# A change to a kernel

A Trainium2 kernel in raw Bass. Each change is traced through the code before it is run; then its result is given, and at the end why.

## The inputs

From the reference program:

~~~python
D_MODEL = 1024
BATCH = 1
SEQ = 512
DEPTH = 2
DEC_BATCH = 8
DEC_SEQ = 8
PAST_LEN = 4096
PAGE_SIZE = 128
D_PLE = 256
D_FF = 2816
D_HALF = D_MODEL // 2
H_A = 4
DK_A = D_HALF // H_A
DV_A = D_HALF // H_A
H_B = 4
DK_B = D_HALF // 2 // H_B
DV_B = D_HALF // H_B
GLA_RANK = 16
GLA_GATE_NORM = 16.0
H_C = 4
DK_C = D_MODEL // H_C
DV_C = 2 * D_MODEL // H_C
ROPE_THETA = 10000.0
CHUNK = 64
EPS = 1e-6
N_AB_LAYERS = (DEPTH + 1) // 2
N_RET_LAYERS = DEPTH // 2
AB_SIZES = (H_A * DK_A, H_A * DK_A, H_A * DV_A, H_A * DV_A,
            H_B * DK_B, H_B * DK_B, H_B * DV_B, GLA_RANK, H_B * DV_B)
RET_SIZES = (H_C * DK_C, H_C * DK_C, H_C * DV_C, H_C * DV_C)
kernel_name = "hgrn2_gla_retnet_macaron_step"
F32 = jnp.float32
_drawn_inputs = setup_inputs
def setup_inputs(seed: int = 0) -> dict:
    key = jax.random.key(seed)
    ks = iter(jax.random.split(key, 40))
    def nrm(shape, scale):
        return jax.random.normal(next(ks), shape, F32) * scale
    def gain(shape):
        return 1.0 + nrm(shape, 0.02)
    d_ab_in = sum(AB_SIZES)
    d_ret_in = sum(RET_SIZES)
    return {
        "x_prompt": nrm((BATCH, SEQ, D_MODEL), 1.0),
        "x_sample": nrm((DEC_BATCH, DEC_SEQ, D_MODEL), 1.0),
        "state_hgrn": nrm((N_AB_LAYERS, DEC_BATCH, H_A, DK_A, DV_A), 0.5),
        "state_gla": nrm((N_AB_LAYERS, DEC_BATCH, H_B, DK_B, DV_B), 0.5),
        "state_ret": nrm((N_RET_LAYERS, DEC_BATCH, H_C, DK_C, DV_C), 0.5),
        "p_prompt": nrm((DEPTH, BATCH, SEQ, D_PLE), 1.0),
        "p_sample": nrm((DEPTH, DEC_BATCH, DEC_SEQ, D_PLE), 1.0),
        "norm_ffn1": gain((DEPTH, D_MODEL)),
        "ffn1_w_in": nrm((DEPTH, D_MODEL, 2 * D_FF), D_MODEL ** -0.5),
        "ffn1_w_out": nrm((DEPTH, D_FF, D_MODEL), D_FF ** -0.5),
        "norm_mix": gain((DEPTH, D_MODEL)),
        "ab_w_in": nrm((N_AB_LAYERS, D_MODEL, d_ab_in), D_MODEL ** -0.5),
        "ab_w_gk2": nrm((N_AB_LAYERS, GLA_RANK, H_B * DK_B), GLA_RANK ** -0.5),
        "ab_b_gk": nrm((N_AB_LAYERS, H_B * DK_B), 0.1),
        "hgrn_lb_logits": nrm((N_AB_LAYERS + 1, H_A * DK_A), 0.5),
        "ab_gn_hgrn": gain((N_AB_LAYERS, DV_A)),
        "ab_gn_gla": gain((N_AB_LAYERS, DV_B)),
        "ab_w_out": nrm((N_AB_LAYERS, H_A * DV_A + H_B * DV_B, D_MODEL), D_MODEL ** -0.5),
        "ret_w_in": nrm((N_RET_LAYERS, D_MODEL, d_ret_in), D_MODEL ** -0.5),
        "ret_gn": gain((N_RET_LAYERS, DV_C)),
        "ret_w_out": nrm((N_RET_LAYERS, H_C * DV_C, D_MODEL), (H_C * DV_C) ** -0.5),
        "norm_ffn2": gain((DEPTH, D_MODEL)),
        "ffn2_w_in": nrm((DEPTH, D_MODEL, 2 * D_FF), D_MODEL ** -0.5),
        "ffn2_w_out": nrm((DEPTH, D_FF, D_MODEL), D_FF ** -0.5),
        "norm_ple": gain((DEPTH, D_MODEL)),
        "ple_w_gate": nrm((DEPTH, D_MODEL, D_MODEL), D_MODEL ** -0.5),
        "ple_w_proj": nrm((DEPTH, D_PLE, D_MODEL), D_PLE ** -0.5),
        "norm_final": gain((D_MODEL,)),
    }
def setup_inputs(seed=0):
    import zlib
    import numpy as np
    out = dict(_drawn_inputs(seed))
    spreads = {}
    factors = {'norm_ffn1': 3.616,
     'ab_gn_hgrn': 20.274,
     'ab_gn_gla': 20.114,
     'ret_gn': 61.032,
     'norm_ffn2': 5.853,
     'norm_ple': 64.0,
     'norm_final': 9.657}
    for name, (base, spread) in spreads.items():
        noise = np.random.default_rng([zlib.crc32(name.encode()), seed]).standard_normal(out[name].shape)
        drawn = base * np.exp(spread * noise) if base else spread * noise
        out[name] = __import__('jax').numpy.asarray(drawn.astype(out[name].dtype))
    for name, factor in factors.items():
        out[name] = (out[name] * factor).astype(out[name].dtype)
    return out
~~~

## The kernel

This version passes the check below. Parts that the changes do not touch are left out, as marked.

~~~python
import numpy as np
import concourse.bass as bass
import concourse.mybir as mybir
F32 = mybir.dt.float32
F32R = mybir.dt.float32r
I32 = mybir.dt.int32
ALU = mybir.AluOpType
ACT = mybir.ActivationFunctionType
P = 128
D = 1024
NB = D // P
TP, TS = 512, 64
T = TP + TS
TH = T // 2
NBAT, LS = 8, 8
# ... lines 16 to 40 left out
N_UNITS = NTILE - HEAD // 2 + 3 * NB // 2
def in_order(steps):
    at = {}
# ... lines 44 to 54 left out
LIFT_ORDER = in_order(((1, 3), (0, 2), (-1, 1), (0, 7), (-1, 5), (0, 4), (-1, 6)))
# ... lines 56 to 64 left out
def reached(order, w, q):
    f, k = divmod(w.v, N_UNITS)
    return f * len(order) + order[k, q]
H = 4
CH = TP // P
BATCHES = (0, 4, 1, 5, 2, 6, 3, 7)
# ... lines 71 to 79 left out
def early(eng, n):
    return n if isinstance(n, int) else eng.to_reg(n)
class Lin:
    def __init__(self, c, k=0, i=None, start=0):
        if i is None or isinstance(i, int):
            c, k = c + k * (i or 0), 0
        self.c, self.k, self.i, self.start = c, k, i, start
    def __add__(self, n):
        return Lin(self.c + n, self.k, self.i, self.start)
    def div(self, d):
        assert self.k % d == 0
        return Lin(self.c // d, self.k // d, self.i, self.start)
    def mod(self, d):
        assert self.k % d == 0
        return self.c % d
    def lowest(self):
        return self.c + self.k * self.start
    def value(self):
        return self.c if not self.k else self.i * self.k + self.c
FROM_ONE = ("taken0", "taken1", "o_done", "oss", "orms", "ot", "omixl", "kl", "turned_out",
            "hid_low", "rkv", "rmix", "rnew", "ratt", "rturned_out")
def count(name, n):
    n = n if isinstance(n, Lin) else Lin(n)
    assert n.lowest() >= 0 and (not n.k or n.lowest() > 0 or name in FROM_ONE), name
    return (n + 1 if name in FROM_ONE else n).value()
def two(ap):
    return ap.rearrange("p (a b) -> p a b", a=2)
def build(nc, d, out):
    at = [16512]
    def sb(name, cols, dt=F32, where=None):
        n = int(np.prod(cols)) * 4
        if where is None:
            where = at[0]
            at[0] = (where + n + 31) // 32 * 32
        return nc.alloc_sbuf_tensor_at(name, [P] + list(cols), dt, offset=where)
# ... lines 115 to 130 left out
    ones = sb("ones", [P])
# ... lines 132 to 142 left out
    spare = at[0] + 4 * T * 4
    hid = [sb("hid_high", [8, T], F32R), sb("hid_low", [8, T], F32R)]
    free = at[0]
    at[0] = free - 2 * 8 * T * 4
# ... lines 147 to 157 left out
    hb = sb("ff_hidden", [2, 4, TH], where=rms_at)
    highs = sb("ff_blocks_b", [21, TH], F32R, where=xh_at)
    snap_a = sb("ff_snap_a", [TH], where=xh_at + 21 * TH * 4)
    snap_z = sb("ff_snap_z", [TH], where=xh_at + 22 * TH * 4)
    snap_u = sb("ff_snap_u", [2, TH], where=xh_at + 23 * TH * 4)
    hsum = sb("ff_hidden_sums", [4, TH], where=xh_at + 25 * TH * 4)
# ... lines 164 to 167 left out
    def slot(unit, q, low):
        first = unit.n % 2
# ... lines 170 to 176 left out
    def bank(unit, q):
        b = XBANK if q == 2 else (ZBANK if q in (3, 5) else WBANK)[unit.v % 2]
        return ps[:, b, 0:TH]
    at[0] = free
# ... lines 181 to 186 left out
    at[0] = free
# ... lines 188 to 204 left out
    S0 = sb("S0", [NBAT, P])
    Sn = sb("Sn", [NBAT, P])
    vm = sb("vm", [2, NBAT, P])
# ... lines 208 to 214 left out
    at[0] = free
# ... lines 216 to 218 left out
    so = sb("so", [2, 4 * P], where=free + 2 * T * 4)
    kdm = sb("kdm", [4, 2 * P], where=sq_at)
# ... lines 221 to 227 left out
    qd = sb("qd", [2, TS + 32])
# ... lines 229 to 237 stand in the diff
    Ds = ctab[0:TS, TP:TP + TS]
# ... lines 239 to 247 left out
    def S(name):
        if name not in sems:
            sems[name] = nc.alloc_semaphore(name)
        return sems[name]
# ... lines 252 to 275 left out
    def landed(n):
        r, c = n.mod(NRAW), n.c
        halves = sum(1 for k in paired if k < c and k % NRAW == r)
        return f"landed{r}", count(f"landed{r}", Lin(16 * (c // NRAW + 1 - halves), 16 * n.k // NRAW, n.i))
# ... lines 280 to 287 left out
    def product_done(eng, w, q):
        eng.wait_ge(S("product"), reached(PE_ORDER, w, q))
    def lo_ready(eng, w, q):
        if q in (3, 4):
            eng.wait_ge(S("lo_made"), w.n + (2 if q == 3 else 1))
        else:
            eng.wait_ge(S("w_low"), reached(SPLIT_ORDER, w, q))
# ... lines 295 to 330 left out
    def ready_k(eng, ns, u, i):
        u = u + -2
        if ns == 1:
            eng.wait_ge(S("k_ready"), count("k_ready", Lin(1, 1, i, 1)))
        else:
            eng.wait_ge(S(f"taken{u.mod(2)}"), count(f"taken{u.mod(2)}", u.div(2) + 1))
    def ready_q(eng, ns, u, i):
        u = u + -2
        if ns == 1:
            eng.wait_ge(S("q_ready"), count("q_ready", Lin(1, 1, i, 1)))
# ... lines 341 to 348 left out
    def _(sp):
# ... lines 350 to 366 left out
        def unit_pieces(w, before):
# ... lines 368 to 374 left out
            sp.wait_ge(S("sum"), reached(SUM_ORDER, before, 3))
            half_piece(w, 0, 0)
            lo_ready(sp, before, 2)
            sp.wait_ge(S("sum"), reached(SUM_ORDER, before, 4))
# ... lines 379 to 402 left out
    def _(pe):
# ... lines 404 to 414 left out
        def unit(n, u, rhs, K, w0=0, before=None, between=None, ks=None):
# ... lines 416 to 419 left out
            if before is None and between is None:
                product(s, w0, rhs, K, slot).then_inc(S("unit"), 1)
                return
            for k in ks or range(K):
# ... lines 424 to 432 left out
                if k == K - 1:
                    last.then_inc(S("unit"), 1)
# ... lines 435 to 446 left out
        def gated_group(ns, n, u, i, pair, previous_norm, following=True):
# ... lines 448 to 489 left out
            def free_turn():
                reached = early(pe, count("turned_out", G("turned_out", turn[0])))
                pe.wait_ge(S("ones"), 1)
                pe.wait_ge(S("turned_out"), reached)
# ... lines 494 to 526 left out
            def outputs(s):
# ... lines 528 to 541 left out
                if s:
                    last.then_inc(S("own_tokens"), 1)
                    pe.wait_ge(S("own_tokens"), count("own_tokens", pair + 1))
# ... lines 545 to 571 left out
            def put_in(k):
                def run(q):
                    for step in between.get((k, q), ()):
                        step()
                return run
            for k in range(2 * ns + (2 if following else 0)):
                unit(n + k, u + k, xin, NB, between=put_in(k))
            if not following:
                for k in range(2 * ns, 2 * ns + 2):
                    unit(n + k, u + k, hin, NB, ks=range(NB - 2), between=put_in(k), before=mixed)
                    put_in(k)(3)
                head_norm(ns, i, pair, 1)
                for block in (NB - 2, NB - 1):
                    for k in range(2 * ns, 2 * ns + 2):
                        unit(n + k, u + k, hin, NB, ks=[block], before=mixed)
        def mixed(k):
            pe.wait_ge(S("omixl"), count("omixl", k + 1))
        def head_norm(ns, i, pair, s):
            pe.wait_ge(S("osq"), count("osq", group_count("osq", ns, i, pair, s + 1)))
            for a in range(2):
                last = nc.tensor.matmul(ps[:, 4 + a, 0:TH], lhsT=ones[:, :],
                                        rhs=hsq[max(s, 0)][:, a * TH:(a + 1) * TH], start=True, stop=True)
            last.then_inc(S("oss"), 1)
        def retention_head(n, u, i, before_last=False, last_head=False):
            R = lambda k, per: Lin(k, per, i)
            def turn_k(kk):
                pe.wait_ge(S("rturned_out"), count("rturned_out", R(kk, 6)))
                if kk == 0:
                    pe.wait_ge(S("rot_k0"), count("rot_k0", R(1, 1)))
                    pe.wait_ge(S("rot_k1"), count("rot_k1", R(1, 1)))
                for c in range(CH):
                    nc.tensor.transpose(ps[:, 7, c * P:(c + 1) * P], rk[:, kk, c * P:(c + 1) * P], ident[:, :])
                nc.tensor.transpose(ps[0:TS, 6, 0:P], rk[:, kk, TP:T], ident[:, :]).then_inc(S("rturned"), 1)
# ... lines 605 to 610 left out
            def scores(j):
# ... lines 612 to 615 left out
                for kk in range(2):
                    if j < 4:
                        last = nc.tensor.matmul(ps[:, 4 + j % 2, 0:TP - P * j], lhsT=rk[:, kk, P * j:P * j + P],
                                                rhs=rq[:, kk, P * j:TP], start=(kk == 0), stop=(kk == 1))
                    else:
                        last = nc.tensor.matmul(ps[0:TS, 6, 0:TS], lhsT=rk[:, kk, TP:T], rhs=rq[:, kk, TP:T],
                                                start=(kk == 0), stop=(kk == 1))
                last.then_inc(S("rscores"), 1)
# ... lines 624 to 634 left out
            def prompt_state(kk):
                pe.wait_ge(S("ro_out"), count("ro_out", R(3 + kk, 5)))
                for j in range(CH):
                    last = nc.tensor.matmul(ps[:, 4 + kk, :], lhsT=kd[:, j, kk * P:(kk + 1) * P], rhs=rvt[:, j, :],
                                            start=(j == 0), stop=(j == CH - 1))
                last.then_inc(S("rstate"), 1)
            def old_states(r):
                if r == 0:
                    pe.wait_ge(S("qd"), count("qd", R(1, 1)))
                    pe.wait_ge(S("qd_pad"), 1)
# ... lines 645 to 657 stand in the diff
                pe.wait_ge(S("rnew"), count("rnew", R(8, 16)))
                for vb in range(4):
                    nc.tensor.matmul(ps[:, 6, vb * TS:(vb + 1) * TS], lhsT=rvt[0:TS, CH, vb * P:(vb + 1) * P],
                                     rhs=ratts[0:TS, :], start=(vb == 0), stop=True, skip_group_check=True)
            def place_old(r):
                pe.wait_ge(S("sel_in"), 16)
                pe.wait_ge(S("rold_out"), count("rold_out", R(r + 1, 2)))
                for vb in range(4):
                    last = nc.tensor.matmul(ps[:, 6, vb * TS:(vb + 1) * TS], lhsT=so[:, r, vb * P:(vb + 1) * P],
                                            rhs=place[:, r, :], start=False, stop=(r == 1), skip_group_check=True)
                if r:
                    last.then_inc(S("ro_done"), 1)
            def new_states(q, kk):
                j = 2 * q + kk
                if j == 0:
                    pe.wait_ge(S("kdm"), count("kdm", R(1, 1)))
                    pe.wait_ge(S("ratt"), count("ratt", R(5, 5)))
                    pe.wait_ge(S("rold_out"), count("rold_out", R(1, 2)))
                elif j == 4:
                    pe.wait_ge(S("ro_out"), count("ro_out", R(5, 5)))
                    pe.wait_ge(S("rold_out"), count("rold_out", R(2, 2)))
                else:
                    pe.wait_ge(S("rnew"), count("rnew", R(2 * j, 16)))
                for a in range(2):
                    rows = slice(32 * a, 32 * a + 32)
                    last = nc.tensor.matmul(ps[:, 6 + a, :], lhsT=kdm[rows, q, kk * P:(kk + 1) * P],
                                            rhs=rvt[rows, CH, :], start=True, stop=True)
                last.then_inc(S("rkv"), 1)
            def mean():
                pe.wait_ge(S("ro_out"), count("ro_out", R(5, 5)))
                pe.wait_ge(S("rstate_out"), count("rstate_out", R(2, 2)))
                for vb in range(4):
                    for a in range(2):
                        last = nc.tensor.matmul(ps[:, 4 + a, 0:TH], lhsT=ones[:, :],
# ... lines 692 to 694 left out
            def variance(vb):
                if vb == 0:
                    pe.wait_ge(S("rcent"), count("rcent", R(4, 4)))
                pe.wait_ge(S("rsq"), count("rsq", R(vb + 1, 4)))
                for a in range(2):
                    last = nc.tensor.matmul(ps[:, 4 + a, 0:TH], lhsT=ones[:, :], rhs=sq[:, vb % 2, a * TH:(a + 1) * TH],
                                            start=(vb == 0), stop=(vb == 3))
                last.then_inc(S("rvar" if vb == 3 else "rsq_read"), 1)
            between = {
# ... lines 704 to 706 left out
                (3, 0): [lambda: scores(3)], (3, 2): [lambda: turn_v(2)],
                (4, 0): [lambda: outputs(0)], (4, 1): [lambda: turn_v(3)], (4, 2): [lambda: outputs(1)],
# ... lines 709 to 720 stand in the diff
                    for step in between.get((k, q), ()):
                        step()
                return run
            for k in range(8 if last_head else 12):
# ... lines 725 to 733 stand in the diff
                projection(n + 12, u + 12, ready=lambda k: R(k + 1, 4))
        def projection(n, u, ready=None, between={}):
            for m in range(NB):
# ... lines 737 to 739 left out
                unit(n + m // 2, u + m, hin, 4, w0=4 * (m % 2), before=wait if m == 0 and ready else None)
                for step in between.get(m, ()):
                    step()
        def pair_product(w, q, free, reached, ready=None):
            past(pe, free, reached)
# ... lines 745 to 771 left out
        def first_unit(norm, n, u, quarter=2):
# ... lines 773 to 775 left out
            unit(n, u, xin, NB, before=lambda k: pe.wait_ge(S("xl_made"), count("xl_made", NB * norm + k + 1)),
                 between=between)
        pe.wait_ge(S("ones"), count("ones", 1))
        for ph_ in phases:
            n, u, norm = Lin(ph_["n"]), Lin(ph_["u"]), ph_["norm"]
            if ph_["kind"] == "ffn":
                j0, units = ph_["j"], ph_["units"]
                first_unit(norm, n, u, quarter=3 if norm in (0, 4) else 2)
                for k in range(1, HEAD):
                    unit(n + k, u + k, xin, NB)
# ... lines 786 to 805 left out
                for m in range(NB):
                    unit(n + m // 2, u + m, lambda r, k: plain[r][:, k, :], TAIL, w0=TAIL * (m % 2),
# ... lines 808 to 851 left out
    def _(act):
        def split(n, used):
# ... lines 854 to 857 left out
            act.wait_ge(S("unit"), count("unit", used))
# ... lines 859 to 875 left out
        def gated_group(ns, n, u, i, pair, previous, following):
# ... lines 877 to 886 left out
            def step(k):
                split(n + (k + 2), u + (k + 1))
# ... lines 889 to 963 left out
        def ffn(norm, n, u, j0, units):
# ... lines 965 to 974 left out
            def source(w, q):
# ... lines 976 to 984 left out
                act.wait_ge(S("sum"), reached(SUM_ORDER, w, {7: 3, 5: 1, 6: 2, 3: 4}[q]))
                return half(w.n + 1, 0) if q == 7 else wsum[:, {5: 0, 6: 1, 3: 2}[q], :]
            def lift(w, q):
                c = slice(0, w.pairs * P)
                src = source(w, q)
                at = LIFT_ORDER[w.v % N_UNITS, q]
# ... lines 991 to 998 left out
            def high(w, q):
# ... lines 1000 to 1003 left out
                if w is units[0] and q == 2:
                    act.wait_ge(S("unit"), count("unit", u + (HEAD - 1)))
# ... lines 1006 to 1010 left out
            def silu(w, a):
                if a:
                    act.wait_ge(S("out2"), w.v + 1)
                else:
                    act.wait_ge(S("out3"), w.v + 1)
                nc.scalar.activation(fa[:, a, :], fa[:, a, :], ACT.Silu).then_inc(S(f"silu{a}"), 1)
# ... lines 1017 to 1060 left out
            for c in range(N_UNITS + 1):
                new, old, older, ahead = stage(units, c)
# ... lines 1063 to 1109 left out
                if ahead:
                    lift(ahead, 6)
                if closes(old):
                    silu(old, 0)
# ... lines 1114 to 1130 left out
        def retention_head(n, u, i, before_last=False, last_head=False):
            R = lambda k, per: Lin(k, per, i)
            o = 8 if last_head else 12
            def step(k):
                split(n + (k + 2), u + (k + 1 if k < o else o + 2 * (k - o + 1)))
# ... lines 1136 to 1141 left out
            def silu(gb):
                act.wait_ge(S(f"taken{(u + 4 + gb).mod(2)}"),
                            count(f"taken{(u + 4 + gb).mod(2)}", (u + 4 + gb).div(2) + 1))
                nc.scalar.activation(rg[:, gb, :], rv[:, gb % 2, :], ACT.Silu).then_inc(S("rgate"), 1)
# ... lines 1146 to 1149 left out
            for kk in range(2):
                if kk:
                    step(0)
                act.wait_ge(S("rturned"), count("rturned", R(1 + kk, 6)))
                for c in range(CH):
                    nc.scalar.activation(kd[:, c, kk * P:(kk + 1) * P], ps[:, 7, c * P:(c + 1) * P], ACT.Copy,
                                         scale=kdec[:, c:c + 1])
                nc.scalar.activation(kd[0:TS, CH, kk * P:(kk + 1) * P], ps[0:TS, 6, 0:P], ACT.Copy, scale=kdecs)\
                    .then_inc(S("rturned_out"), 1)
            step(1)
            turned_v(0)
            for k in range(2, 4):
                turned_v(k - 1)
                step(k)
            def old_out(r):
                act.wait_ge(S("rold"), count("rold", R(r + 1, 2)))
                nc.scalar.activation(so[:, r, :], ps[:, 7, :], ACT.Copy).then_inc(S("rold_out"), 1)
# ... lines 1167 to 1169 left out
            old_out(0)
            step(4)
            silu(0)
            output(2)
            output(3)
            step(5)
            silu(1)
# ... lines 1177 to 1190 stand in the diff
                if vb >= 2:
                    act.wait_ge(S("rsq_read"), count("rsq_read", R(vb - 1, 3)))
                nc.scalar.activation(sq[:, vb % 2, :], ro[:, vb, :], ACT.Square).then_inc(S("rsq"), 1)
            step(9)
            act.wait_ge(S("rvar"), count("rvar", R(1, 1)))
            nc.scalar.activation(two(rr), ps[:, 4:6, 0:TH], ACT.Sqrt, bias=eps, scale=1.0 / 512).then_inc(S("rrms"), 1)
# ... lines 1197 to 1202 stand in the diff
            if not last_head:
                step(10)
                step(11)
                for k in range(12, 12 if before_last else 16):
                    step(k)
# ... lines 1208 to 1211 left out
        split(Lin(0), 0)
        split(Lin(1), 0)
        for m in range(NB):
            norm_prep(0, m, lambda: act.wait_ge(S(f"x_in{m}"), count(f"x_in{m}", 16)))
        for ph_ in phases:
            n, u, norm = Lin(ph_["n"]), Lin(ph_["u"]), ph_["norm"]
# ... lines 1218 to 1227 left out
            elif ph_["kind"] == "ab":
# ... lines 1229 to 1237 left out
                with act.Fori(1, H - 1) as i:
                    gated_group(1, Lin(n.c, 4, i, 1), Lin(u.c, 4, i, 1), i, None,
# ... lines 1240 to 1253 left out
            elif ph_["kind"] == "ret":
                for k in range(4):
                    split(n + (k + 2), u + (k + 1))
                with act.Fori(0, H - 2) as i:
                    retention_head(Lin(n.c + 4, N_RET, i), Lin(u.c + 4, 12 + NB, i), i)
                retention_head(n + (4 + (H - 2) * N_RET), u + (4 + (H - 2) * (12 + NB)), H - 2, before_last=True)
                n, u = n + (H - 1) * N_RET, u + (4 + (H - 1) * (12 + NB) - NB)
                retention_head(n, u, H - 1, last_head=True)
# ... lines 1262 to 1282 left out
    def _(dve):
# ... lines 1284 to 1292 left out
        def scaled(dst, u):
            dve.wait_ge(S("unit"), count("unit", u + 1))
            nc.vector.tensor_tensor(two(dst), pair_of(u), two(rinv[:, :]), ALU.mult).then_inc(S(f"taken{u.mod(2)}"), 1)
        def add_to_x(m, u, scale):
            dve.wait_ge(S("unit"), count("unit", u + 1))
# ... lines 1298 to 1309 left out
        def gated_group(ns, n, u, i, pair, previous, following):
            G = lambda name, k: group_count(name, ns, i, pair, k)
            U = gU[:, :] if ns == 1 else decay[:, pair, :]
            def picked(lev):
                for s in range(ns):
                    j = lev * ns + s
                    reached = early(dve, count("scores", G("scores", j + 1)))
                    dve.wait_ge(S("masks_in"), 16)
                    dve.wait_ge(S("scores"), reached)
# ... lines 1319 to 1359 left out
            def gated(s):
                dve.wait_ge(S("sig"), count("sig", G("sig", 4 if ns == 1 else s + 1)))
                nc.vector.tensor_tensor(gate[:, s, :], gate[:, s, :], s1[:, :], ALU.mult).then_inc(S("gate"), 1)
# ... lines 1363 to 1444 left out
            if following:
# ... lines 1446 to 1449 left out
                else:
                    dve.wait_ge(S("unit"), count("unit", u + (2 * ns + 2)))
# ... lines 1452 to 1454 left out
        def ffn(norm, n, u, j0, units):
            f = j0 // TAIL
            def head_scaled(dst, k):
                past(dve, "head_gated", HEAD // 2 * f + k // 2)
                dve.wait_ge(S("unit"), count("unit", u + (k + 1)))
# ... lines 1460 to 1480 left out
            def low(w, q):
                c = slice(0, w.pairs * P)
                if q in (1, 2):
                    dve.wait_ge(S("act_high"), reached(ACT_HIGH_ORDER, w, q))
                else:
                    dve.wait_ge(S("pool_high"), reached(POOL_HIGH_ORDER, w, q))
                if w is units[0] and q in (1, 5, 6):
                    src = {1: half(w.n, 0), 5: wsum[:, 0, :], 6: wsum[:, 1, :]}[q]
                else:
# ... lines 1490 to 1492 left out
                    else:
                        dve.wait_ge(S("lifted"), reached(SPLIT_ORDER, w, q) - 3 * (f + 1))
# ... lines 1495 to 1557 left out
            def hidden_sum(j, t):
# ... lines 1559 to 1568 left out
                if t == 1:
                    if j == 0:
                        dve.wait_ge(S("unit"), count("unit", u + HEAD))
# ... lines 1572 to 1621 left out
            for c in range(N_UNITS + 1):
                new, old, older, ahead = stage(units, c)
# ... lines 1624 to 1668 left out
                if closes(old):
                    if ahead:
                        low(ahead, 5)
                        low(ahead, 6)
# ... lines 1673 to 1687 left out
                if ahead:
                    low(ahead, 5)
# ... lines 1690 to 1699 left out
                if ahead:
                    low(ahead, 6)
# ... lines 1702 to 1707 left out
        def keys_ready(i, ahead):
            h = i + ahead
            dve.wait_ge(S("sig"), count("sig", group_count("sig", 1, i, None, 4 * ahead + 2)))
            nc.vector.tensor_scalar(gU[:, :], s1[:, :], one_lb_at(h), lb_at(h), ALU.mult, ALU.add)
            nc.vector.tensor_scalar(gk[:, :], s2[:, :], one_lb_at(h), None, ALU.mult).then_inc(S("k_ready"), 1)
        def queries_ready(i, ahead):
            dve.wait_ge(S("sig"), count("sig", group_count("sig", 1, i, None, 4 * ahead + 3)))
# ... lines 1715 to 1731 left out
        def one_lb_at(i):
            return bounds[:, 1, i, :]
# ... lines 1734 to 1740 stand in the diff
                nc.vector.tensor_tensor(rtd[:, :], rz[:, 1, :], sinT[:, :], ALU.mult).then_inc(S("rot_a"), 1)
                dve.wait_ge(S("rot_a"), count("rot_a", R(first, 2)))
                nc.vector.tensor_tensor(dst[:, 0, :], dst[:, 0, :], rtd[:, :], ALU.subtract).then_inc(S(second), 1)
            tail[0]()
            scaled(rz[:, 0, :], u)
            split(n + 2)
            tail[1]()
            scaled(rz[:, 1, :], u + 1)
# ... lines 1749 to 1754 stand in the diff
            scaled(rz[:, 0, :], u + 2)
            split(n + 5)
            scaled(rz[:, 1, :], u + 3)
            rotate(rk, "rot_k0", 2, 3)
        def retention_head(n, u, i, before_last=False, last_head=False):
            R = lambda k, per: Lin(k, per, i)
            def picked(j):
                dve.wait_ge(S("rscores"), count("rscores", R(j + 1, 5)))
# ... lines 1763 to 1768 left out
                    nc.vector.tensor_tensor(ratts[0:TS, :], ps[0:TS, 6, 0:TS], Ds, ALU.mult).then_inc(S("ratt"), 1)
# ... lines 1770 to 1776 stand in the diff
                picked(k)
                if k >= 2:
                    dve.wait_ge(S("rturned"), count("rturned", R(k + 1, 6)))
# ... lines 1780 to 1786 stand in the diff
                if gb >= 2:
                    dve.wait_ge(S("rgate"), count("rgate", R(gb - 1, 4)))
                else:
                    dve.wait_ge(S("rturned"), count("rturned", R(5 + gb, 6)))
                scaled(rv[:, gb % 2, :], u + (4 + gb))
                split(n + (6 + gb))
            def centred():
                dve.wait_ge(S("rmean"), count("rmean", R(1, 1)))
                for vb in range(4):
                    nc.vector.scalar_tensor_tensor(out=two(ro[:, vb, :]), in0=ps[:, 4:6, 0:TH], scalar=-1.0 / 512,
                                                   in1=two(ro[:, vb, :]), op0=ALU.mult, op1=ALU.add)\
                        .then_inc(S("rcent"), 1)
            def gated():
                dve.wait_ge(S("rgate"), count("rgate", R(4, 4)))
                for vb in range(4):
                    dve.wait_ge(S("rsq"), count("rsq", R(vb + 1, 4)))
                    nc.vector.scalar_tensor_tensor(out=ro[:, vb, :], in0=ro[:, vb, :], scalar=gnormR[:, vb:vb + 1],
                                                   in1=rg[:, vb, :], op0=ALU.mult, op1=ALU.mult)\
                        .then_inc(S("rnorm"), 1)
            def normed():
# ... lines 1807 to 1811 left out
                    nc.vector.tensor_tensor(ro[:, vb, :], ro[:, vb, :], rr, ALU.mult).then_inc(S("rmix"), 1)
# ... lines 1813 to 1826 stand in the diff
                gated()
# ... lines 1828 to 1830 left out
                normed()
                projected(6)
                projected(7)
# ... lines 1834 to 1841 stand in the diff
                if m % 2 == 1:
# ... lines 1843 to 1859 left out
        split(Lin(0))
        split(Lin(1))
# ... lines 1862 to 1871 left out
        for ph_ in phases:
            n, u, norm = Lin(ph_["n"]), Lin(ph_["u"]), ph_["norm"]
# ... lines 1874 to 1884 left out
            elif ph_["kind"] == "ab":
# ... lines 1886 to 1888 left out
                dve.wait_ge(S("unit"), count("unit", u + 1))
# ... lines 1890 to 1903 left out
                with dve.Fori(1, H - 1) as i:
                    gated_group(1, Lin(n.c, 4, i, 1), Lin(u.c, 4, i, 1), i, None,
# ... lines 1906 to 1938 left out
            else:
# ... lines 1940 to 1951 left out
                for m in range(NB):
                    dve.wait_ge(S("unit"), count("unit", u + (m + 1)))
# ... lines 1954 to 1970 left out
    def _(pool):
# ... lines 1972 to 1982 left out
        def gated_group(ns, u, i, pair, previous):
            G = lambda name, k: group_count(name, ns, i, pair, k)
            U = gU[:, :] if ns == 1 else decay[:, pair, :]
            reached = early(pool, count("turned_out", G("turned_out", 0)))
            pool.wait_ge(S("ones"), 1)
            pool.wait_ge(S("turned_out"), reached)
# ... lines 1989 to 1993 left out
            reached = early(pool, count("kl", G("kl", 0)))
            pool.wait_ge(S("ones"), 1)
            pool.wait_ge(S("kl"), reached)
# ... lines 1997 to 2029 left out
            reached = early(pool, count("turned_out", G("turned_out", 2 * ns + 3)))
            pool.wait_ge(S("ones"), 1)
            pool.wait_ge(S("turned_out"), reached)
            dst = out["hgrn_p"][i] if ns == 1 else out["gla_p"][pair]
            pool.dma_start(dst, St[:, CH - 1, :]).then_inc(S("S_out"), 16)
            reached = early(pool, count("turned_out", G("turned_out", 2 * ns + 4)))
            pool.wait_ge(S("ones"), 1)
            pool.wait_ge(S("turned_out"), reached)
# ... lines 2038 to 2050 left out
        def ffn(f, u, units):
# ... lines 2052 to 2062 left out
            def high(w, q):
# ... lines 2064 to 2067 left out
                else:
                    pool.wait_ge(S("sum"), reached(SUM_ORDER, w, {7: 3, 5: 1, 6: 2, 3: 4}[q]))
# ... lines 2070 to 2072 left out
                if w is units[0] and q in (7, 3, 4):
                    pool.wait_ge(S("unit"), u + (HEAD - 1 if q == 7 else HEAD))
                nc.gpsimd.tensor_copy(slot(w, q, 0)[:, c], src[:, c]).then_inc(S("pool_high"), 1)
            def weight_sum(w, s):
# ... lines 2077 to 2083 left out
                elif s == 2:
# ... lines 2085 to 2087 left out
                    pool.wait_ge(S("sum"), reached(SUM_ORDER, w, 1))
# ... lines 2089 to 2091 left out
                else:
                    half_landed(pool, w, "12")
                    pool.wait_ge(S("lo_made"), w.n)
                    pool.wait_ge(S("sum"), reached(SUM_ORDER, w, 2))
# ... lines 2096 to 2105 left out
            for c in range(N_UNITS + 1):
                new, old, older, ahead = stage(units, c)
# ... lines 2108 to 2112 left out
                if ahead:
                    weight_sum(ahead, 1)
                    high(ahead, 5)
                if new and not closes(old):
                    high(new, 4)
                if ahead:
                    weight_sum(ahead, 2)
                    high(ahead, 6)
                if new and closes(old):
                    high(new, 4)
                if ahead:
                    weight_sum(ahead, 3)
        def load_tables(h):
            pool.dma_start(ctab[:, :], d["ctab"][h]).then_inc(S("ctab_in"), 16)
        def rotate(u, R, dst, k, a, done):
# ... lines 2128 to 2130 left out
            nc.gpsimd.tensor_tensor(rtp[:, :], rz[:, 0, :], sinT[:, :], ALU.mult).then_inc(S("rot_b"), 1)
            pool.wait_ge(S("rot_b"), count("rot_b", R(a, 2)))
# ... lines 2133 to 2138 stand in the diff
            nc.gpsimd.tensor_tensor(qd[:, :, 0:TS], rq[:, :, TP:T], qdec.unsqueeze(1).broadcast_to([P, 2, TS]), ALU.mult)\
                .then_inc(S("qd"), 1)
            pool.wait_ge(S("rturned_out"), count("rturned_out", R(2, 6)))
            pool.wait_ge(S("rot_k0"), count("rot_k0", R(1, 1)))
            pool.wait_ge(S("rot_k1"), count("rot_k1", R(1, 1)))
            pool.wait_ge(S("sel_in"), 16)
# ... lines 2145 to 2157 stand in the diff
                pool.wait_ge(S("rstate_out"), reached)
                pool.dma_start(out["ret_p"][i], rSt[:, :, :]).then_inc(S("rSt_stored"), 16)
            for q in range(4):
                reached = early(pool, count("rnew", R(4 * q + 4, 16)))
# ... lines 2162 to 2174 stand in the diff
                rotate(u + 8, lambda k, per: R(k + per, per), rq, 1, 1, "rot_q1")
            for vb in range(4):
# ... lines 2177 to 2179 left out
            if not last_head:
                rotate(u + 8, lambda k, per: R(k + per, per), rk, 3, 2, "rot_k1")
            pool.wait_ge(S("rSt_stored"), count("rSt_stored", R(16, 16)))
        nc.gpsimd.memset(ones[:, :], 1.0).then_inc(S("ones"), 1)
        for ph_ in phases:
# ... lines 2185 to 2187 left out
            elif ph_["kind"] == "ab":
# ... lines 2189 to 2194 left out
                gated_group(1, Lin(u0 + 3), 0, None, None)
                with pool.Fori(1, H) as i:
                    gated_group(1, Lin(u0 + 3, 4, i, 1), i, None, (1, i, None, -1))
                gated_group(2, Lin(u0 + 3 + 4 * H), None, 0, (1, H - 1, None, 0))
                gated_group(2, Lin(u0 + 3 + 4 * H + N_GLA), None, 1, (2, None, 0, 1))
                heads_low(2, None, 1, 1)
            elif ph_["kind"] == "ret":
# ... lines 2202 to 2204 left out
                for b in range(4):
                    pool.dma_start(rS0[:, b, :, :], d["s_ret"][BATCHES[b]]).then_inc(S(f"rS0_in{b}"), 16)
                pool.dma_start(sel[:, :], d["sel"]).then_inc(S("sel_in"), 16)
                nc.gpsimd.memset(qd[:, :, TS:TS + 32], 0.0).then_inc(S("qd_pad"), 1)
                pool.wait_ge(S("rope_in"), count("rope_in", 32))
                load_tables(0)
                u0 = Lin(ph_["u"])
                rotate(u0, lambda k, per: Lin(k), rq, 1, 1, "rot_q1")
                rotate(u0, lambda k, per: Lin(k), rk, 3, 2, "rot_k1")
                with pool.Fori(0, H - 2) as i:
                    retention_head(Lin(ph_["u"] + 4, 12 + NB, i), i)
# ... lines 2216 to 2223 stand in the diff
            norm_total(norm + 1)
    block_cm.__exit__(None, None, None)
# ... lines 2226 to 2324 left out
def kernel(**inputs):
# ... lines 2326 to 2341 left out
    s_ret = a["state_ret"][0].transpose(1, 0, 2, 3).reshape(H * NBAT, 2, P, 4 * P).transpose(0, 2, 1, 3)
# ... lines 2343 to 2368 left out
~~~

## The check

Each version is built for the chip and then run in the instruction-level simulator with its race detector on. The run must end, and the outputs must be finite and agree with the reference within bounds. A version can fail by a data race, a semaphore race, a deadlock, NaN or inf, wrong values, a read of memory that it has not written, or a refusal by the build. The simulator fills memory that was never written with NaN and refuses most reads of bytes that still belong to an earlier tile.

## Change 1, to the kernel above

~~~diff
--- before.py
+++ after.py
@@ -229,9 +229,15 @@
     rS0 = sb("rS0", [4, 2, 4 * P])
     rSt = sb("rSt", [2, 4 * P])
     ctab = sb("ctab", [CT])
+    second_at = [spare - 4 * T * 4, spare - 4 * T * 4 + 16 * P * 2, spare + 4 * T * 4, spare + 4 * T * 4 + 16 * P * 2]
+    rS1 = [sb(f"rS1_{b}", [2, 4 * P], where=second_at[b]) for b in range(4)]
     cosT = sb("cosT", [T])
     sinT = sb("sinT", [T])
+    last_at = [free, free + (2 + 2) * T * 4, free + (2 + 2) * T * 4 + 32 * P, at[0] - 2 * T * 4]
+    rS1_last = [sb(f"rS1_last_{b}", [2, 4 * P], where=last_at[b]) for b in range(4)]
     sel = sb("sel", [2 * TS + 4])
+    def state(b, last_head):
+        return rS0[:, b, :, :] if b < 4 else (rS1_last if last_head else rS1)[b - 4][:, :, :]
     ro = sb("ro", [4, T], where=spare)
     rg = sb("rg", [4, T], where=spare + 8 * T * 4)
     Dm = ctab[:, 0:TP]
@@ -645,13 +651,16 @@
                     pe.wait_ge(S("rturned_out"), count("rturned_out", R(6, 6)))
                 else:
                     pe.wait_ge(S("rnew"), count("rnew", R(8, 16)))
+                if r:
+                    pe.wait_ge(S("rS1_in"), count("rS1_in", Lin(64, 64, i)))
                 for j in range(4):
-                    pe.wait_ge(S(f"rS0_in{j}"), count(f"rS0_in{j}", Lin(16 * (r + 1), 32, i)))
+                    if not r:
+                        pe.wait_ge(S(f"rS0_in{j}"), count(f"rS0_in{j}", Lin(16, 16, i)))
                 for kk in range(2):
                     for j in range(4):
                         b = BATCHES[4 * r + j]
                         last = nc.tensor.matmul(ps[32 * j:32 * j + 32, 7, :], lhsT=qd[:, kk, LS * b:LS * b + 32],
-                                                rhs=rS0[:, j, kk, :], start=(kk == 0), stop=(kk == 1))
+                                                rhs=state(4 * r + j, last_head)[:, kk, :], start=(kk == 0), stop=(kk == 1))
                 last.then_inc(S("rold"), 1)
             def own_tokens():
                 pe.wait_ge(S("ratt"), count("ratt", R(5, 5)))
@@ -709,12 +718,12 @@
                 (4, 3): [lambda: scores(4), lambda: old_states(0)],
                 (5, 0): [lambda: new_states(0, 0)], (5, 1): [lambda: outputs(2), lambda: new_states(0, 1)],
                 (5, 2): [lambda: new_states(1, 0)], (5, 3): [lambda: outputs(3), lambda: new_states(1, 1)],
-                (6, 0): [lambda: prompt_state(0)], (6, 2): [lambda: prompt_state(1)],
-                (7, 2): [lambda: old_states(1)], (7, 3): [own_tokens, lambda: place_old(0)],
-                (8, 0): [lambda: place_old(1)], (8, 1): [lambda: new_states(2, 0)],
-                (8, 2): [lambda: new_states(2, 1)], (8, 3): [lambda: new_states(3, 0)],
-                (9, 0): [lambda: new_states(3, 1), mean], (9, 3): [lambda: variance(0)],
-                (10, 0): [lambda: variance(1)], (10, 1): [lambda: variance(2), lambda: variance(3)],
+                (6, 0): [lambda: prompt_state(0)], (6, 1): [lambda: old_states(1)],
+                (6, 2): [lambda: prompt_state(1)], (6, 3): [own_tokens, lambda: place_old(0)],
+                (7, 0): [lambda: place_old(1)], (7, 1): [lambda: new_states(2, 0)],
+                (7, 2): [lambda: new_states(2, 1)], (7, 3): [lambda: new_states(3, 0)],
+                (8, 0): [lambda: new_states(3, 1)], (8, 1): [mean], (9, 0): [lambda: variance(0)],
+                (9, 1): [lambda: variance(1)], (9, 2): [lambda: variance(2)], (9, 3): [lambda: variance(3)],
             }
             def put_in(k):
                 def run(q):
@@ -725,9 +734,7 @@
                 unit(n + k, u + k, xin, NB, between=put_in(k))
             if last_head:
                 projection(n + 8, u + 8, between={
-                    0: [lambda: place_old(1), lambda: new_states(2, 0)],
-                    1: [lambda: new_states(2, 1), lambda: new_states(3, 0)],
-                    2: [lambda: new_states(3, 1), mean], 4: [lambda: variance(0), lambda: variance(1)],
+                    0: [lambda: new_states(3, 1)], 1: [mean], 4: [lambda: variance(0), lambda: variance(1)],
                     5: [lambda: variance(2), lambda: variance(3)]})
                 projection(n + 12, u + (8 + NB), ready=lambda k: Lin(4 * (H - 1) + k + 1))
             elif not before_last:
@@ -1177,14 +1184,15 @@
             for kk in range(2):
                 act.wait_ge(S("rstate"), count("rstate", R(kk + 1, 2)))
                 nc.scalar.activation(rSt[:, kk, :], ps[:, 4 + kk, :], ACT.Copy).then_inc(S("rstate_out"), 1)
+                if kk == 0:
+                    old_out(1)
             step(6)
             silu(2)
-            old_out(1)
-            step(7)
-            silu(3)
             act.wait_ge(S("ro_done"), count("ro_done", R(5, 5)))
             nc.scalar.activation(ro[:, :, TP:T], ps[:, 6, 0:4 * TS].rearrange("p (v t) -> p v t", v=4), ACT.Copy)\
                 .then_inc(S("ro_out"), 1)
+            step(7)
+            silu(3)
             step(8)
             for vb in range(4):
                 act.wait_ge(S("rcent"), count("rcent", R(vb + 1, 4)))
@@ -1197,6 +1205,8 @@
             if last_head:
                 step(10)
                 step(11)
+            if not last_head:
+                act.wait_ge(S("rS1_out"), count("rS1_out", R(64, 64)))
             for vb in range(4):
                 act.wait_ge(S("rmix"), count("rmix", R(vb + 1, 4)))
                 nc.scalar.activation(hid[0][:, vb, :], ro[:, vb, :], ACT.Copy).then_inc(S("rmixh"), 1)
@@ -1734,7 +1744,7 @@
         def lb_at(i):
             return bounds[:, 0, i, :]
         def queries_keys(n, u, R, norm_steps=None):
-            tail = norm_steps or [lambda: None] * 3
+            tail = norm_steps or [lambda: None] * 4
             def rotate(dst, second, first, k):
                 dve.wait_ge(S(f"taken{(u + k).mod(2)}"), count(f"taken{(u + k).mod(2)}", (u + k).div(2) + 1))
                 nc.vector.tensor_tensor(dst[:, 0, :], rz[:, 0, :], cosT[:, :], ALU.mult)
@@ -1749,6 +1759,7 @@
             split(n + 3)
             tail[2]()
             rotate(rq, "rot_q0", 1, 1)
+            tail[3]()
             split(n + 4)
             dve.wait_ge(S("rot_q0"), count("rot_q0", R(1, 1)))
             dve.wait_ge(S("rot_q1"), count("rot_q1", R(1, 1)))
@@ -1770,7 +1781,7 @@
             def new_states(q, kk):
                 dve.wait_ge(S("rkv"), count("rkv", R(2 * q + kk + 1, 8)))
                 for a in range(2):
-                    st = rS0[:, (2 * q + a) % 4, kk, :]
+                    st = state(2 * q + a, last_head)[:, kk, :]
                     nc.vector.scalar_tensor_tensor(out=st, in0=st, scalar=gam, in1=ps[:, 6 + a, :],
                                                    op0=ALU.mult, op1=ALU.add).then_inc(S("rnew"), 1)
             for k in range(4):
@@ -1780,7 +1791,7 @@
                 scaled(rv[:, k % 2, :], u + k)
                 split(n + (k + 2))
             for gb in range(4):
-                for q, kk in ((), ((0, 0), (0, 1), (1, 0)), ((1, 1),), ())[gb]:
+                for q, kk in ((), ((0, 0), (0, 1), (1, 0)), ((1, 1),), ((2, 0), (2, 1)))[gb]:
                     new_states(q, kk)
                 if gb == 0:
                     picked(4)
@@ -1813,14 +1824,12 @@
             if last_head:
                 def projected(m):
                     add_to_x(m, u + (8 + m), 1.0)
+                new_states(3, 0)
                 projected(0)
-                new_states(2, 0)
+                new_states(3, 1)
                 projected(1)
                 split(n + 10)
-                new_states(2, 1)
-                new_states(3, 0)
                 projected(2)
-                new_states(3, 1)
                 centred()
                 projected(3)
                 split(n + 11)
@@ -1834,8 +1843,7 @@
                 split(n + 13)
                 return
             queries_keys(n + 8, u + 8, lambda k, per: R(k + per, per),
-                         [lambda: (new_states(2, 0), new_states(2, 1)),
-                          lambda: (new_states(3, 0), new_states(3, 1), centred(), gated()), normed])
+                         [lambda: (new_states(3, 0), new_states(3, 1), centred()), gated, lambda: None, normed])
             if before_last:
                 return
             for m in range(NB):
@@ -2133,6 +2141,17 @@
             nc.gpsimd.tensor_tensor(dst[:, 1, :], dst[:, 1, :], rtp[:, :], ALU.add).then_inc(S(done), 1)
         def retention_head(u, i, before_last=False, last_head=False):
             R = lambda k, per: Lin(k, per, i)
+            def second_states():
+                reached = early(pool, count("unit", u))
+                pool.wait_ge(S("ones"), 1)
+                pool.wait_ge(S("unit"), reached)
+                for b in range(4, NBAT):
+                    if last_head and b == 5:
+                        pool.wait_ge(S("rscores"), count("rscores", R(5, 5)))
+                        pool.wait_ge(S("qd"), count("qd", R(1, 1)))
+                    pool.dma_start(state(b, last_head), d["s_ret"][Lin(BATCHES[b], NBAT, i).value()]).then_inc(S("rS1_in"), 16)
+            if not last_head:
+                second_states()
             pool.wait_ge(S("ctab_in"), count("ctab_in", R(16, 16)))
             pool.wait_ge(S("rot_q0"), count("rot_q0", R(1, 1)))
             pool.wait_ge(S("rot_q1"), count("rot_q1", R(1, 1)))
@@ -2145,13 +2164,14 @@
             nc.gpsimd.tensor_tensor(kdm[0:TS, :, :], kd[0:TS, CH, :].unsqueeze(1).broadcast_to([TS, 4, 2 * P]),
                                     row_of[0:TS, :].unsqueeze(2).broadcast_to([TS, 4, 2 * P]), ALU.mult)\
                 .then_inc(S("kdm"), 1)
-            def reload(b):
-                reached = early(pool, count(f"rS_out{b % 4}", Lin(16 * (b // 4 + 1), 32, i)))
+            if last_head:
+                second_states()
+            def next_states(b):
+                reached = early(pool, count(f"rS_out{b}", R(16, 16)))
                 pool.wait_ge(S("ones"), 1)
-                pool.wait_ge(S(f"rS_out{b % 4}"), reached)
-                ahead = Lin(BATCHES[(b + 4) % NBAT] + (b + 4) // NBAT * NBAT, NBAT, i)
-                pool.dma_start(rS0[:, b % 4, :, :], d["s_ret"][ahead.value()])\
-                    .then_inc(S(f"rS0_in{b % 4}"), 16)
+                pool.wait_ge(S(f"rS_out{b}"), reached)
+                pool.dma_start(rS0[:, b, :, :], d["s_ret"][Lin(BATCHES[b] + NBAT, NBAT, i).value()])\
+                    .then_inc(S(f"rS0_in{b}"), 16)
             def store_prompt():
                 reached = early(pool, count("rstate_out", R(2, 2)))
                 pool.wait_ge(S("ones"), 1)
@@ -2162,13 +2182,13 @@
                 pool.wait_ge(S("ones"), 1)
                 pool.wait_ge(S("rnew"), reached)
                 for b in (2 * q, 2 * q + 1):
-                    pool.dma_start(out["ret_s"][Lin(BATCHES[b], NBAT, i).value()], rS0[:, b % 4, :, :])\
-                        .then_inc(S(f"rS_out{b % 4}"), 16)
+                    pool.dma_start(out["ret_s"][Lin(BATCHES[b], NBAT, i).value()], state(b, last_head))\
+                        .then_inc(S(f"rS_out{b}" if b < 4 else "rS1_out"), 16)
                 if q == 1:
                     store_prompt()
-                if q == 1 or (q == 3 and not last_head):
-                    for b in range(2 * q - 2, 2 * q + 2):
-                        reload(b)
+            if not last_head:
+                for b in range(4):
+                    next_states(b)
             if not last_head:
                 load_tables(i + 1)
             if not last_head:
@@ -2216,8 +2236,10 @@
                 retention_head(u0 + (4 + (H - 2) * (12 + NB)), H - 2, before_last=True)
                 retention_head(u0 + (4 + (H - 1) * (12 + NB) - NB), H - 1, last_head=True)
                 for b in range(4):
-                    pool.wait_ge(S(f"rS0_in{b}"), count(f"rS0_in{b}", 16 * 2 * H))
-                    pool.wait_ge(S(f"rS_out{b}"), count(f"rS_out{b}", 32 * H))
+                    pool.wait_ge(S(f"rS0_in{b}"), count(f"rS0_in{b}", 16 * H))
+                    pool.wait_ge(S(f"rS_out{b}"), count(f"rS_out{b}", 16 * H))
+                pool.wait_ge(S("rS1_in"), count("rS1_in", 64 * H))
+                pool.wait_ge(S("rS1_out"), count("rS1_out", 64 * H))
             else:
                 pool.wait_ge(S("hid_low"), count("hid_low", ph_["j"]))
                 pool.dma_start(praw[:, :, :], d["pT"][ph_["layer"]]).then_inc(S("praw_in"), 16)
~~~

### Trace

1. Hunks in order.
   - SBUF names: `rS1` (4 × 4096 bytes, in the `hid` area), `rS1_last` (from `free`, and over `cosT`/`sinT`), and `state(b, last_head)`.
   - PE `old_states`: `rS1_in` at 64 per head, `rS0_in{j}` at 16 per head.
   - PE `between`: `old_states(1)` goes to (6,1), `place_old(1)` to (7,0), `new_states(2..3)` to units 7 and 8, `mean` to (8,1), variance to unit 9. The last head's projection steps shrink.
   - ACT: `old_out(1)` goes between the two `rstate` copies, the `ro` copy before `step(7)`, and an `rS1_out` wait precedes the `hid[0]` writes.
   - DVE: a fourth tail, `state` in `new_states`, (2,0) and (2,1) at gb 3, `centred` and `normed` moved.
   - Pool: `second_states`, `next_states` and stores by `state`; final counts.

2. Addresses. T*4 is 2304, and `spare` is the `hid` start plus 9216, that is `hid[0]` block 4. `second_at[0..1]` cover 8192 bytes of `hid[0]` blocks 0–3 (9216). `second_at[2..3]` start at `spare + 9216`, `hid[1]` block 0, and cover 8192 of blocks 0–3. `ro` takes `hid[0]` blocks 4–7 and `rg` starts at `spare + 8 * T * 4`, `hid[1]` block 4. No overlap among live buffers of a head, and `at[0]` does not grow.

3. Can a load of `rS1` overwrite a `hid` that the previous projection still reads? `second_states` waits on `unit` at `u`. The head's u steps by 12+NB and its projection uses u+12 to u+19, so `unit >= u` means that the whole projection has finished. For head 0, u is four units into the phase, past the preceding projection. The previous head's stores from `rS1` were already waited for by ACT (`rS1_out`, R(64,64)) before `rmixh`, which the projection's operands follow. DMA against DMA is therefore ordered through a completion count.

4. Can `hid` be written while the stores still read `rS1`? `hid[0]` blocks 0–3 are written by ACT after the new wait: head 0 at 64, head 1 at 128, head H-2 at 192. `hid[1]` is written in lines 2177–2179, which are left out; its low part is taken from what `rmixh` announces, so nothing printed contradicts the order. The last head skips the wait because its states sit in `rS1_last`, while `hid` holds head H-2's mix.

5. Shared DMA counts. The Trainium skill's DMA page warns that two DMAs in flight on one semaphore make intermediate values meaningless. PE waits only for the full 64 of four loads. The next four are issued after `unit >= u`, or for the last head after that head's own Pool waits, both behind PE's previous wait. `rS1_out` likewise: four stores per head and a wait for all 64; the last head's stores need its `rnew`, which needs its `rold_out`, and ACT issues that after its wait in head H-2. Each `rS0_in{b}` gets 16 at the start and 16 per `next_states` (heads 0 to H-2), 16·H in total. `rS_out{b}` also totals 16·H.

6. `rS1_last`. `last_at[3] = at[0] - 4608` is exactly `cosT`, 4096 of 4608 bytes with `sinT`. The last head rotates nothing, and its own rotations ended at `rot_q0/q1/k0/k1`, which Pool waits for before issuing these loads. `last_at[0]` is `free`. `last_at[1]` and `[2]` are 8192 bytes from `free + 9216`, after the 4096 that `so` overlays. Lines 216–218 and 221–222, which name these buffers, are left out. The guard at b == 5 (`rscores` 5 and `qd`) covers readers of rotated queries and keys in `[1]` and `[2]`; the earlier rotation waits cover `rz`. Which buffer stands at `free` cannot be read here, so this remains an uncertainty.

7. PE from unit 5 on, PSUM. `old_states(1)` at (6,1) writes bank 7 after `rnew` R(8,16), so `new_states(1,1)` has been read out. `own_tokens` at (6,3) writes bank 6, also after `rnew` 8. `place_old(1)` waits `rold_out` 2. `new_states(2,0)` waits `ro_out` R(5,5) (bank 6 copied) and `rold_out` 2 (bank 7 copied). Bank pair 6/7 is closed by semaphores on each turn.

8. Deadlock on ACT? After `silu(1)` it takes `rstate` 1 at (6,0), `rold` 2 at (6,1), `rstate` 2 at (6,2). Unit 6 needs `step(4)` and unit 7 `step(5)`, both issued before. Then come `step(6)` (`unit` at u+7), `silu(2)` (taken u+6, DVE gb 2), and `ro_done` from (7,0), inside unit 7. The copy frees (7,1). `step(7)` splits n+9, while unit 8 uses n+8 from `step(6)`. No cycle.

9. DVE. gb 2 runs (1,1) (rkv 4, from (5,3)), then scales u+6 and splits n+8. gb 3 runs (2,0) and (2,1) (rkv 5 and 6, from (7,1) and (7,2)), giving `rnew` 12; PE's (3,0) at (7,3) wants `rnew` 12 and holds. DVE then waits unit u+8, which PE finishes without it. `tail[0]` gives `rnew` 14 for (8,0), then 16, and `centred` takes `rmean` from (8,1). Counts close.

10. `gated` as `tail[1]` waits `rsq` 4, which needs `rsq_read` 2 from (9,1); unit 9 needs split n+9 and the pair of u+7, both given. (9,3) yields `rvar`; `step(9)` wants unit u+10, which is unit 9; `rrms` lets `normed` run in `tail[3]`. ACT then waits `rS1_out`, fed by Pool after `rnew` 16, with no ACT result needed in between except `rstate_out`, long given. Units 10 and 11 use splits n+10 and n+11, from `step(8)` and `step(9)`.

11. Rotating rq before `normed`: is `so` overwritten too early, if rotated data lies there? DVE is already past `rmean`, and `mean` follows `place_old(1)` on PE, whose matmuls complete in program order. `kdm` at `sq_at` is read last at (8,0), before `mean`; ACT's squares wait `rcent`. Whether `rr` shares bytes with a rotation temporary is in left-out lines.

12. Last head. Only units 0–7 run `between`, and these now include `new_states(3,0)` at (7,3). Projection 0 adds (3,1), which wants `rnew` 14; DVE does (3,0) before `projected(0)`. `mean` after m = 1 meets `centred` after `projected(2)`; m = 2 and 3 need only the pairs freed by `projected(0)` and `projected(1)`. m = 4 needs n+10, split by DVE after `projected(1)` and by ACT in `step(8)` at unit u+10. Variance at 4 and 5 matches.

13. Pool in the last head waits `rscores` 5, reached at (4,3), where `old_states(0)` needs of the states only `rS0`; `kdm` is already issued, so (5,0) is not held. `old_states(1)` then waits 64·H. No circle.

14. In-place updates: DVE overwrites `state(4..7)` after `rkv` 5 and up, behind `rold_out` 2, so PE has read them; the loads reach DVE through PE's `rS1_in` wait. `Lin(BATCHES[b] + NBAT, NBAT, i)` ends at row H·8-1 at most for i = H-2.

15. Weighing: every printed count closes. The riskiest new access is the `rS1` load into `hid`, closed by `pool.wait_ge(S("unit"), reached)` with ACT's `rS1_out` wait. What remains open is the unseen layout under `rS1_last` and its reuse in the next phase, which Pool's final `rS1_out` wait precedes on its own queue. The forecast is a pass, with a data race as the main alternative.

Verdict before the run: it passes the check (chance of passing: 73 in 100).

### Result

The version passed the check.

## Why change 1 passed

A near version deadlocked:

~~~text
DeadlockException: Deadlock detected!
simulate(): machine quiescent with 11 timeline(s) still parked — deadlock:
  Core 0: DVE waits for ACT, ACT waits for DVE.
  The program has branches, so an instruction said to be still to come may never run.
  Core 0: DVE is stuck at I-33623 (TensorTensor, kernel.py:1298): hi_made (Sem198) is 279 and must be >= 280. ACT I-25984 (Activation, kernel.py:866) adds 1 on each pass of its loop, and ACT is stuck in that loop at I-26148; 123 more instructions would add to it.
[cut]
~~~

From that version to this one:

~~~diff
--- before.py
+++ after.py
@@ -1760,6 +1760,6 @@
             tail[2]()
             rotate(rq, "rot_q0", 1, 1)
+            tail[3]()
             split(n + 4)
-            tail[3]()
             dve.wait_ge(S("rot_q0"), count("rot_q0", R(1, 1)))
             dve.wait_ge(S("rot_q1"), count("rot_q1", R(1, 1)))
~~~

The easiest place to break is where DVE's `normed` stands relative to its weight splits. In a head that is not the last, ACT waits for `rmix` in the four `hid[0]` copies and only afterwards runs `step(10)`. By `split(n + (k + 2), ...)` that step makes the high part of unit n+12.

DVE enters `queries_keys` with `n + 8`, so its `split(n + 4)` is also unit n+12 and needs ACT's high part. `normed`, the fourth tail, is what increments `rmix`.

The near version had `split(n + 4)` before `tail[3]()`. DVE waited for ACT's split, while ACT waited for DVE's `rmix`. The message gives DVE at `hi_made` 279 with 280 needed and ACT parked in its loop at I-26148. That this is the `rmix` wait is likely, since the instruction's wait is not printed.

Here `tail[3]()` precedes `split(n + 4)`, so `rmix` is posted first. `normed` itself needs `rvar` from (9,3) and ACT's `step(9)`, neither of which needs n+12. In the earlier passing kernel `normed` was `tail[2]`, also ahead of that split.

The deciding rule comes from the code's two queue orders; the message confirms the cycle.

On a chip. No chip run of this version is shown, and a pass in the simulator leaves that open.

The trace in hindsight. The forecast was right. Steps 8 to 10 decided it by following ACT, DVE and PE around units 6 to 9. 

The decisive pair was not tested, though. Step 10 says "`rrms` lets `normed` run in `tail[3]`" and stops at units 10 and 11. It never sets `tail[3]()` against `split(n + 4)`, which is unit n+12, or against ACT's `step(10)` behind the `rmix` waits.

Steps 4, 6 and 11 leaned on left-out lines for `hid[1]`, the buffer at `free` and `rr`. The run raised no race there, which settles those doubts for the checker only.

To carry over. When a step that feeds another engine is moved among weight splits, compare both engines' queue orders. The signal the other engine awaits before making split n+12 must be issued before this engine's own wait for that split.
